# A change to a kernel

A Trainium2 kernel in raw Bass. Each change is traced through the code before it is run; then its result is given, and at the end why.

## The inputs

From the reference program:

~~~python
D_MODEL = 1024
BATCH = 1
SEQ = 256
DEPTH = 1
DN_HEADS = 4
DN_HEAD_DIM = 128
DN_WIDTH = DN_HEADS * DN_HEAD_DIM
DN_CONV = 4
DN_CHUNK = 64
MB_HEADS = 8
MB_HEAD_DIM = 64
MB_WIDTH = MB_HEADS * MB_HEAD_DIM
MB_BLOCK = 256
MB_TOPK = 3
MB_QCHUNK = 32
N_BRANCH = 2
IN_COLS = 4 * DN_WIDTH + 2 * DN_HEADS + 4 * MB_WIDTH + N_BRANCH * D_MODEL
NORM_EPS = 1e-6
LRU_W = 256
LRU_BLOCKS = 4
LRU_BLOCK_W = LRU_W // LRU_BLOCKS
LRU_C = 8.0
CONV_W = 4
MLSTM_HEADS = 4
MLSTM_HEAD_DIM = 64
MLSTM_W = MLSTM_HEADS * MLSTM_HEAD_DIM
MLSTM_CHUNK = 64
SB_HEADS = 4
SB_HEAD_DIM = 64
SB_W = SB_HEADS * SB_HEAD_DIM
SB_BLOCK = 128
FF = ((8 * D_MODEL // 3 + 255) // 256) * 256
EPS = 1e-6
SPLIT_SIZES = (LRU_W, LRU_W, 2 * MLSTM_W, MLSTM_W, MLSTM_W, MLSTM_HEADS, MLSTM_HEADS,
               SB_W, SB_W, SB_W, D_MODEL, D_MODEL, D_MODEL)
IN_COLS_2 = sum(SPLIT_SIZES)
GRID_W = 64
N_MEM = 256
HEAD_DIM = 64
NA_HEADS = 6
NA_WIDTH = NA_HEADS * HEAD_DIM
NA_WIN_ROWS = 8
NA_WIN_COLS = 16
def setup_inputs(seed=0):
    out = dict(first_inputs(seed))
    for name, value in second_inputs(seed + 1).items():
        if name != "x":
            out[name + "_2"] = value
    for name, value in third_inputs(seed + 2).items():
        if name != "x":
            out[name + "_3"] = value
    return out
def setup_inputs(seed=0):
    import zlib
    import numpy as np
    out = dict(_drawn_inputs(seed))
    spreads = {}
    factors = {'g_pre': 3.109,
     'g_post': 3.6,
     'dn_norm_g': 3.835,
     'norm_mix_g_2': 2.998,
     'lru_ba_2': 8.0,
     'lru_bx_2': 8.0,
     'mlstm_ig_b_2': 31.297,
     'norm_mix_g_3': 3.825,
     'norm_mem_g_3': 26.001,
     'na_rpb_3': 35.48,
     'rw_mu_w_3': 33.098,
     'rw_w2_3': 8.598,
     'rw_a0_3': 3.324,
     'rw_k_k_3': 43.4,
     'rw_k_a_3': 4.801,
     'rw_ln_g_3': 45.096,
     'rw_ln_b_3': 43.984,
     'norm_ffn_g_3': 23.167,
     'norm_final_g_3': 8.112,
     'norm_ffn_g_2': 5.696}
    for name, (base, spread) in spreads.items():
        noise = np.random.default_rng([zlib.crc32(name.encode()), seed]).standard_normal(out[name].shape)
        drawn = base * np.exp(spread * noise) if base else spread * noise
        out[name] = jnp.asarray(drawn.astype(out[name].dtype))
    for name, factor in factors.items():
        out[name] = (out[name] * factor).astype(out[name].dtype)
    return out
~~~

## The kernel

This version passes the check below. Parts that the changes do not touch are left out, as marked.

~~~python
from collections import Counter
from contextlib import ExitStack
import concourse.bass as bass
from concourse import mybir
import numpy as np
F32 = mybir.dt.float32
ALU = mybir.AluOpType
ACT = mybir.ActivationFunctionType
AX_X = mybir.AxisListType.X
P = 128
S = 256
TT = S // P
D = 1024
DC = D // P
BANK = 512
TILE = 512
RING = 6
SLOT = DC * TILE
PAD = 4
# ... lines 20 to 27 left out
FF = ((8 * D // 3 + 255) // 256) * 256
FFC = FF // P
NA_H, RW_H, MEM_H, HD = 6, 6, 4, 64
RW_W = RW_H * HD
RW_M = RW_H * 2 * TT
GRID = 64
NA_ROWS, NA_COLS = 8, 16
EXP, CAP, EFF = 16, 2 * S // 16, 2 * D
# ... lines 36 to 99 left out
        self.engine, self.sem, self.n = engine, sem, 0
# ... lines 101 to 111 left out
        self.ring = sb("ring", RING * SLOT)
        self.chan = sb("chan", 20, CHW)
        self.tok = sb("tok", TT * 3840)
        self.xs = sb("xs", TT, D)
        self.small = sb("small", TT, 16)
        self.x = sb("x", TT, D)
        self.xn = sb("xn", TT, D)
        self.hT = sb("hT", DC, S)
# ... lines 120 to 127 left out
        self.ps = ctx.enter_context(nc.psum_tensor("ps", [P, 8, BANK], F32))
        def sem(name):
            return ctx.enter_context(nc.semaphore(name))
        self.sem = sem
# ... lines 132 to 134 left out
        self.w_landed = [sem(f"w_landed{u}") for u in range(RING)]
        self.tile_done = [sem(f"tile_done{u}") for u in range(RING)]
        self.psum_free = [sem(f"psum_free{u}") for u in range(2)]
# ... lines 138 to 140 left out
        self.products = sem("products")
        self.vectors = sem("vectors")
# ... lines 143 to 145 left out
        self.count = {"products": 0, "vectors": 0, "activations": 0, "pools": 0, "loads": 0}
# ... lines 147 to 150 left out
    def tokens(self, width):
        return self.tok[:, 0:TT * width].rearrange("p (t n) -> p t n", t=TT)
# ... lines 153 to 160 left out
    def const(self, name):
        at, n = self.places[name]
        return self.constants[:, at:at + n]
# ... lines 164 to 166 left out
    def starts(self):
        return self.count["products"], self.count["vectors"], self.count["activations"]
    def advance(self, **steps):
        for name, n in steps.items():
            self.count[name] += n
# ... lines 172 to 184 left out
    for slot, before, dst, src in loads:
        sp.wait_ge(k.tile_done[slot], before + 1)
        sp.dma_start(dst, src).then_inc(k.w_landed[slot], 16)
def each_tile(engine, n, first_slot, body, skip=0):
    if n // 2 > skip // 2:
        with engine.Fori(skip // 2, n // 2) as i:
            for u in range(2):
                body(i, u, (first_slot + u) % 2)
    if n % 2 and skip < n:
        body(n // 2, 0, first_slot)
# ... lines 195 to 197 left out
        for part in parts:
# ... lines 199 to 207 left out
        for part in parts:
            part["skip"] = min(early, part["tiles"])
            assert part["skip"] in (0, 2, part["tiles"])
            early -= part["skip"]
    def tile(self, part, n, slot):
        dst = self.k.ring[:, slot * SLOT:(slot + 1) * SLOT].rearrange("p (c n) -> p c n", n=TILE)
        return dst[:, 0:self.chunks, 0:part["width"]], part["w"](n)
    def ahead(self):
        loads = []
        for part in self.parts:
# ... lines 218 to 221 left out
def project(k, hT, stream, narrow=None, vector=None, between=None, sync=None, gpsimd=None, ahead=()):
    nc = k.nc
    chunks = stream.chunks
    p0, v0, a0 = k.starts()
# ... lines 226 to 233 left out
    with nc.Block() as block:
        @block.sync
        def _(sp):
            if sync:
                sync(sp)
            for n, part in enumerate(stream.parts):
                beside(n, "sync", sp)
                def load(i, u, slot):
                    dst, src = stream.tile(part, 2 * i + u, slot)
                    sp.wait_ge(k.tile_done[slot], i + (part["start"][slot] + 1))
                    sp.dma_start(dst, src).then_inc(k.w_landed[slot], 16)
# ... lines 245 to 247 left out
        def _(pe):
            for index, part in enumerate(stream.parts):
                if narrow and index == 1:
                    w, out, n, landed = narrow
# ... lines 252 to 259 left out
                src = part.get("src", hT)
                def multiply(i, u, slot):
                    wt = k.ring[:, slot * SLOT:(slot + 1) * SLOT].rearrange("p (c n) -> p c n", n=TILE)
                    pe.wait_ge(k.w_landed[slot], i * 16 + 16 * (part["start"][slot] + 1))
                    pe.wait_ge(k.psum_free[slot], i + (part["copied"][slot] + 1))
                    if part["channel_major"]:
                        for n in range(width // P):
                            for c in range(chunks):
                                last = nc.tensor.matmul(k.ps[:, 2 * slot + n // 2, (n % 2) * S:(n % 2 + 1) * S],
                                                        wt[:, c, n * P:(n + 1) * P], src[:, c, 0:S],
                                                        start=c == 0, stop=c == chunks - 1)
                    else:
                        for t in range(TT):
                            for c in range(chunks):
                                last = nc.tensor.matmul(k.ps[:, 2 * slot + t, 0:width], src[:, c, t * P:(t + 1) * P],
                                                        wt[:, c, 0:width], start=c == 0, stop=c == chunks - 1)
                    last.then_inc(k.tile_done[slot], 1)
# ... lines 277 to 286 left out
                def copy(i, u, slot):
                    act.wait_ge(k.tile_done[slot], i + (part["start"][slot] + 2))
                    for b, n in copies(part):
                        last = nc.scalar.activation(part["out"](2 * i + u, b), shaped(k.ps[:, 2 * slot + b, 0:n], part),
                                                    part.get("func", ACT.Copy), scale=part.get("scale", 1.0))
                    last.then_inc(k.psum_free[slot], 1)
# ... lines 293 to 302 left out
    k.advance(products=1 if narrow else 0, activations=1 if narrow else 0)
def wait_copied(k, dve, part):
    first, n = part["first_slot"], part["tiles"]
    for slot, m in ((first, (n + 1) // 2), (1 - first, n // 2)):
# ... lines 307 to 311 left out
    def tile(n):
        return w[0, :, bass.ds(n * width + first, width)].rearrange("(c p) n -> p c n", p=P)
# ... lines 314 to 326 left out
def tok_part(k, w, col, width, tiles, rows, at, func=ACT.Copy):
    return {"w": columns(w, col, width), "width": width, "tiles": tiles, "channel_major": False,
            "out": to_tok(k, rows, at, width), "func": func}
def gate_part(k, w, col, tiles, gate, chunk=0):
# ... lines 331 to 343 left out
        for half in range(2):
# ... lines 345 to 348 left out
        self.rows = k.xs
        self.mixed = k.xn[:, :, :].rearrange("p t n -> p (t n)").rearrange("p (c s) -> p c s", s=S)
        self.before = self.STEPS if earlier else Counter()
# ... lines 352 to 355 left out
        self.turned, self.hT_act, self.hT_dve = (m.turned, m.hT_act, m.hT_dve) if m else [k.sem(f"{name}_{what}") for what in ("turned", "hT_act", "hT_dve")]
# ... lines 357 to 377 left out
                    last = nc.tensor.matmul(k.ps[:, i % 4, n * S:(n + 1) * S], w[:, c, (2 * p + n) * P:(2 * p + n + 1) * P], br["rows"](c),
                                            start=c == 0, stop=c == br["chunks"] - 1)
# ... lines 380 to 382 left out
                last.then_inc(k.tile_done[br["slot"]], 1)
def merge_branches(k, dve, m):
    nc = k.nc
    for p in range(DC // 2):
        pair = slice(2 * p, 2 * p + 2)
        for b, br in enumerate(m.branches):
# ... lines 389 to 394 left out
                dve.wait_ge(k.tile_done[br["slot"]], br["before"] + 2)
            sums = k.ps[:, i % 4, :].rearrange("p (c s) -> p c s", s=S)
            gate = br["gate"][:, pair, :]
# ... lines 398 to 410 left out
    slot, before = m.out[c // 4]
# ... lines 412 to 422 left out
        last = k.nc.tensor.transpose(k.ps[:, 4 + 2 * t + c // 4, c % 4 * P:(c % 4 + 1) * P], m.rows[:, t, c * P:(c + 1) * P], k.const("ident"))
# ... lines 424 to 428 left out
        last = k.nc.scalar.activation(k.hT[:, c, t * P:(t + 1) * P], k.ps[:, 4 + 2 * t, c * P:(c + 1) * P], ACT.Copy, scale=gain(c))
# ... lines 430 to 433 left out
        last = k.nc.vector.tensor_scalar(k.hT[:, c, t * P:(t + 1) * P], k.ps[:, 5 + 2 * t, (c - DC // 2) * P:(c - DC // 2 + 1) * P], gain(c), None, ALU.mult)
# ... lines 435 to 437 left out
        self.sums, self.half, self.root, self.rstd = [k.stat[:, 8 * n:8 * n + 8] for n in range(4)]
# ... lines 439 to 442 left out
def first_merge(k, m, tiles, ahead):
    nc = k.nc
    st = MergeStats(k)
    gate, gain = k.tok[:, 1536:1536 + D], k.tok[:, 2560:2560 + D]
# ... lines 447 to 459 left out
            issue(k, sp, [tile["load"] for tile in tiles])
# ... lines 461 to 484 left out
                pe.wait_ge(k.w_landed[tile["slot"]], 16 * (tile["before"] + 1))
# ... lines 486 to 494 left out
            project_rows(mixed_tile, 2, 1, range(DC)).then_inc(k.tile_done[mixed_tile["slot"]], 1)
            project_rows(narrow_tile, 3, 1, range(DC)).then_inc(k.tile_done[narrow_tile["slot"]], 1)
# ... lines 497 to 544 left out
                    act.wait_ge(k.tile_done[mixed_tile["slot"]], mixed_tile["before"] + 2)
# ... lines 546 to 549 left out
                    act.wait_ge(k.tile_done[narrow_tile["slot"]], narrow_tile["before"] + 2)
# ... lines 551 to 605 left out
def convolve(k, dve, first, chunks, weights, dst):
    nc = k.nc
    for tap in range(4):
        for c in range(chunks):
            src = k.chan[:, first + c, PAD - 3 + tap:PAD - 3 + tap + S]
# ... lines 611 to 616 left out
class GateFill:
# ... lines 618 to 622 left out
        for w, gate in tiles:
# ... lines 624 to 630 left out
        for i, (slot, before, gate) in enumerate(self.tiles):
# ... lines 632 to 645 left out
    def copy(self, k, act, unit):
        slot, before, gate = self.tiles[unit // 2]
        if unit % 2 == 0:
            act.wait_ge(self.done, unit // 2 + 1)
        else:
            act.wait_ge(k.tile_done[slot], before + 2)
        pair = slice(unit % 2 * 2, unit % 2 * 2 + 2)
        k.nc.scalar.activation(gate[:, pair, :], k.ps[:, unit % 4, :].rearrange("p (c s) -> p c s", s=S), ACT.Sigmoid).then_inc(self.read, 1)
# ... lines 654 to 662 left out
        before = 4 * (n - 1)
# ... lines 664 to 673 left out
    before = 4 * 5
# ... lines 675 to 685 left out
def invert_vector(k, dve, A_t, A21_t, X, Y, U, whole, whole_done):
# ... lines 687 to 690 left out
    def sums(bank, at=0):
        return k.ps[:, bank, at:at + 256].rearrange("p (m n) -> p m n", m=4)
    for n in range(1, 6):
        before = 4 * (n - 1)
# ... lines 695 to 701 left out
    before = 4 * 5
# ... lines 703 to 724 left out
    for half in range(2):
# ... lines 726 to 745 left out
def head(k, x, ahead):
    nc = k.nc
    early, late = parameter_loads(k)
    rstd, sums = k.stat[:, 0:TT], k.stat[:, TT:2 * TT]
    rows = k.tok[:, 0:2 * D]
    cw = condition(k)
    turned_bank = (4, 5, 7, 0)
    p0, v0, a0 = k.starts()
# ... lines 754 to 777 left out
            nc.tensor.transpose(k.ps[:, 6, P:2 * P], k.param_rows[:, 0, :], k.const("ident")).then_inc(k.products, 1)
# ... lines 779 to 792 left out
                        last = nc.tensor.transpose(chunk(c)[:, t * P:(t + 1) * P], k.xn[:, t, c * P:(c + 1) * P], k.const("ident"))
# ... lines 794 to 848 left out
    k.advance(pools=1, products=DC // 2 + 2, vectors=2 + TT + MOD_TILES // 2, activations=2 + MOD_TILES // 2)
# ... lines 850 to 855 left out
        self.tok = self.take(2 * TT * 512)
# ... lines 857 to 863 left out
        self.beta, self.g, self.g_neg, self.G, self.eG, self.eGr, self.t1, self.t2 = [k.stat[:, 8 * n:8 * n + 8] for n in range(8)]
        self.ea, self.G_neg = k.stat[:, 64:68], k.stat[:, 72:80]
def delta_inputs(k, s, parts):
# ... lines 867 to 872 left out
    p0, v0, a0 = k.starts()
    p0, a0 = p0 + 1, a0 + 1
# ... lines 875 to 884 left out
    post_gate_landed, post_gate_done = [k.sem(f"post_gate_{what}") for what in ("landed", "done")]
    def sync(sp):
        for dst, src in late:
# ... lines 888 to 913 left out
        nc.vector.tensor_tensor(diag, over(k.const("ident"), 8), along(s.G, P), ALU.mult).then_inc(k.vectors, 1)
# ... lines 915 to 962 left out
        nc.tensor.transpose(k.ps[:, 5, 0:P], k.param_rows[:, 1, :], k.const("ident"))
# ... lines 964 to 972 left out
        def copy(act):
            act.wait_ge(post_gate_done, n + 1)
            nc.scalar.copy(post_gate_rows(k)[:, n * TILE:(n + 1) * TILE], k.ps[:, 6 + n, :])
# ... lines 976 to 991 left out
                nc.tensor.transpose(k.ps[:, 4 + t, h * P:(h + 1) * P], qkv[:, 4 + h, t * P:(t + 1) * P], k.const("ident"))
                last = nc.tensor.transpose(k.ps[:, 6 + t, h * P:(h + 1) * P], qkv[:, 8 + h, t * P:(t + 1) * P], k.const("ident"))
# ... lines 994 to 1017 left out
def delta_and_attention(k, s, fill, qT, kT, v, scale, mask, gate, out, yT, ahead):
# ... lines 1019 to 1032 left out
    half = MB_H // 2
# ... lines 1034 to 1042 left out
    def sums(u):
# ... lines 1044 to 1052 left out
    turned, copied, mixed, finished = [k.sem(f"moba_{what}") for what in ("turned", "copied", "mixed", "finished")]
    y_turned, zeroed = k.sem("first_y_turned"), k.sem("delta_zeroed")
    with nc.Block() as block:
# ... lines 1056 to 1063 left out
        def _(pe):
            more = fill.products(k, pe)
# ... lines 1066 to 1069 left out
                last = nc.tensor.transpose(k.ps[:, 4 + n // 4, (n % 4) * P:(n % 4 + 1) * P], A(n), k.const("ident"))
# ... lines 1071 to 1139 left out
                        last = nc.tensor.transpose(k.ps[:, bank + c // 2, c % 2 * S + t * P:c % 2 * S + (t + 1) * P], src[:, t, c * P:(c + 1) * P], k.const("ident"))
# ... lines 1141 to 1241 left out
        def _(act):
# ... lines 1243 to 1245 left out
            def copy(u):
                act.wait_ge(turned, u + 1)
                n = keys(u) // P * half * P
                b = turned_bank[u]
                nc.scalar.copy(probs_t[u], k.ps[:, b:b + n // BANK, :].rearrange("p b n -> p (b n)")).then_inc(copied, 1)
# ... lines 1251 to 1256 left out
            nc.scalar.activation(s.t1, s.t1, ACT.Sqrt, bias=k.const("eps"), scale=1.0 / DN_D).then_inc(out_root, 1)
# ... lines 1258 to 1273 left out
def first_layer(k, x):
    nc, w = k.nc, k.ins["w_in"]
    k.tiles[0:MOD_TILES] = [1] * MOD_TILES
    rows = k.tokens(1536)
    stream = Stream(k, [
# ... lines 1279 to 1288 left out
    project(k, k.hT, stream, narrow=(k.narrow_w[:, 0:64].rearrange("p (c n) -> p c n", n=8), k.small[:, :, 0:8], 8, 16 * LATE), ahead=fill.loads[0:2], **beside)
# ... lines 1290 to 1300 left out
    stream = second_layer_stream(k)
# ... lines 1302 to 1322 left out
def lru_and_weights(k, s, parts, out):
# ... lines 1324 to 1327 left out
    p0, v0, a0 = k.starts()
# ... lines 1329 to 1336 left out
    def sync(sp):
        sp.wait_ge(k.pools, q0 + 1)
        for n, name in enumerate(("lru_wa_2", "lru_wx_2")):
            for half in range(2):
                q = slice(64 * half, 64 * half + 64)
                src = k.ins[name][0].rearrange("(c r) i j -> r i c j", r=2)[half]
                sp.dma_start(s.gates_w[q, n, :, q], src).then_inc(k.loads, 16)
# ... lines 1344 to 1370 left out
    def rows(act):
# ... lines 1372 to 1379 left out
        nc.scalar.activation(r, k.chan[:, 2:4, PAD:PAD + S], ACT.Gelu_apprx_tanh).then_inc(k.activations, 1)
    def vector(dve):
# ... lines 1382 to 1387 left out
        dve.sem_inc(k.vectors, 1)
        dve.wait_ge(k.activations, SOFTPLUS)
        nc.vector.scalar_tensor_tensor(out=s.f, in0=s.f, scalar=0.0, in1=s.mag, op0=ALU.min, op1=ALU.subtract).then_inc(k.vectors, 1)
# ... lines 1391 to 1396 left out
        nc.vector.tensor_tensor(s.diag, over(k.const("ident"), 8), along(s.rows, P), ALU.mult).then_inc(k.vectors, 1)
        wait_copied(k, dve, parts[1])
        convolve(k, dve, 4, 4, lambda tap, c: k.col("conv_mlstm_w_2", tap * 4 + c), s.qk)
        dve.sem_inc(k.vectors, 1)
# ... lines 1401 to 1427 left out
def memory_and_sticks(k, s, fill, out, yT, m):
# ... lines 1429 to 1432 left out
    W = S + P
# ... lines 1434 to 1444 left out
    lifted, weighed, scored, weights = [k.sem(f"mlstm_{what}") for what in ("lifted", "weighed", "scored", "weights")]
    turned, copied, mixed, finished = [k.sem(f"mlstm_{what}") for what in ("turned", "copied", "mixed", "finished")]
    z_done, z_read, kept, summed, inside, summed_up = [k.sem(f"sticks_{what}") for what in ("z_done", "z_read", "kept", "summed", "inside", "summed_up")]
    passed, exps, sticks_done, y_copied, y_turned = [k.sem(f"sticks_{what}") for what in ("passed", "exps", "done", "y_copied", "y_turned")]
    with nc.Block() as block:
        @block.sync
        def _(sp):
            issue(k, sp, m.loads[2:3])
            sp.dma_start(*m.loads[1][2:]).then_inc(m.branches[1]["landed"], 16)
# ... lines 1454 to 1456 left out
        def _(pe):
            more = fill.products(k, pe)
# ... lines 1459 to 1468 left out
            def turn_weights(t):
                pe.wait_ge(weights, t + 1)
# ... lines 1471 to 1473 left out
                last.then_inc(turned, 1)
# ... lines 1475 to 1486 left out
            def sums(g):
# ... lines 1488 to 1495 left out
            def values(g):
                pe.wait_ge(exps, g + 1)
                for n, h in enumerate((2 * g, 2 * g + 1)):
# ... lines 1499 to 1502 left out
                    last = nc.tensor.matmul(k.ps[:, 4 + 2 * g, d], z[:, h, S:W], v(1, h), start=False, stop=True)
                last.then_inc(sticks_done, 1)
            def turn_y(bank, src):
                for c in range(2):
                    for t in range(TT):
                        last = nc.tensor.transpose(k.ps[:, bank, c * S + t * P:c * S + (t + 1) * P], src[:, t, c * P:(c + 1) * P], k.const("ident"))
# ... lines 1509 to 1525 left out
            sums(0)
# ... lines 1527 to 1530 left out
            sums(1)
# ... lines 1532 to 1539 left out
        def _(dve):
            for t in range(TT):
# ... lines 1542 to 1544 left out
                nc.vector.tensor_tensor(w_s[t], w_s[t], along(mu[t], (t + 1) * P), ALU.subtract).then_inc(lifted, 1)
            for t in range(TT):
# ... lines 1547 to 1553 left out
                last.then_inc(weights, 1)
                dve.wait_ge(weights, t + 1)
# ... lines 1556 to 1565 left out
            def read_sticks(g):
                dve.wait_ge(z_done, g + 1)
                k.vchain(nc.vector.tensor_scalar(z[:, pair(g)], k.ps[:, 4 + 2 * g:6 + 2 * g, 0:W], SB_D ** -0.5, None, ALU.mult))
                softplus_vector(k, dve, z[:, pair(g)], mag[:, pair(g)]).then_inc(z_read, 1)
            def keep(g):
# ... lines 1571 to 1573 left out
                nc.vector.tensor_tensor(sp_[:, pair(g), S:W], sp_[:, pair(g), S:W], over(k.const("upper_strict"), 2), ALU.mult).then_inc(inside, 1)
            def pass_on(g):
                dve.wait_ge(summed, g + 1)
                k.vchain(nc.vector.tensor_tensor(z[:, pair(g)], z[:, pair(g)], k.ps[:, 4 + 2 * g:6 + 2 * g, 0:W], ALU.subtract))
                nc.vector.tensor_tensor(z[:, pair(g), 0:P], z[:, pair(g), 0:P], over(k.const("neg_not_upper_strict"), 2), ALU.add)
                nc.vector.tensor_tensor(z[:, pair(g), S:W], z[:, pair(g), S:W], over(k.const("neg_not_upper_strict"), 2), ALU.add).then_inc(passed, 1)
# ... lines 1580 to 1595 left out
        def _(act):
# ... lines 1597 to 1600 left out
            def copy(t):
                act.wait_ge(turned, t + 1)
                nc.scalar.copy(w_t[t].rearrange("p j h q -> p (j h q)"), k.ps[:, turned_bank[t]:turned_bank[t] + t + 1, :].rearrange("p b n -> p (b n)")).then_inc(copied, 1)
# ... lines 1604 to 1608 left out
                nc.scalar.activation(z[:, pair(g)], z[:, pair(g)], ACT.Exp).then_inc(exps, 1)
            weigh(0)
            weigh(1)
            copy(0)
            fill.copy(k, act, 0)
            copy(1)
            fill.copy(k, act, 1)
            softplus(0)
            fill.copy(k, act, 2)
            softplus(1)
            fill.copy(k, act, 3)
            exponential(0)
            act.wait_ge(y_turned, 1)
            nc.scalar.copy(yT[:, 0:2, :], k.ps[:, 5, :].rearrange("p (c s) -> p c s", s=S))
            fill.copy(k, act, 4)
            exponential(1)
            fill.copy(k, act, 5)
            fill.copy(k, act, 6)
            fill.copy(k, act, 7)
def ffn_slot(k, slot):
    return k.ring[:, slot * SLOT:(slot + 1) * SLOT].rearrange("p (g c n) -> p g c n", g=2, n=S)
def ffn_part(k):
    w = k.ins["w_ffn_in_2"][0].rearrange("(c p) (g n) -> p g c n", p=P, g=2)
    return {"w": lambda n: w[:, :, :, bass.ds(n * S, S)], "width": 2 * S, "tiles": FF // S}
class FfnStream(Stream):
    def tile(self, part, n, slot):
        return ffn_slot(self.k, slot), part["w"](n)
def gated_ffn(k, dst, stream, early, ahead):
# ... lines 1637 to 1681 stand in the diff
        for slot, first, n in ((2, 0, 4), (3, 4, 4), (4, 8, 4), (5, 12, 4), (0, 16, 4), (1, 20, 2)):
            before = k.claim(slot)
            self.tiles.append((slot, before, first, n))
            w = k.ins["w_ffn_out_2"][0][first * P:(first + n) * P, :].rearrange("(c p) n -> p c n", p=P)
            self.loads.append((slot, before, k.slot(slot, D)[:, 0:n, :], w))
        self.early, self.late = self.loads[0:4], self.loads[4:6]
        self.out_done, self.added, self.scaled, self.stats_ready, self.twice_ready, self.weighed = [
            k.sem(f"ffn_{what}") for what in ("out_done", "added", "scaled", "stats_ready", "twice_ready", "weighed")]
        self.normed, self.turned, self.hT_act, self.hT_dve = [k.sem(f"ffn_{what}") for what in ("normed", "turned", "hT_act", "hT_dve")]
        self.gain_landed = k.sem("ffn_gain_landed")
        self.before = Counter()
        self.rows = k.xn
    def wait_out(self, k, engine, t, h):
        if (t, h) == (1, 1):
            slot, before, _, _ = self.tiles[3]
            engine.wait_ge(k.tile_done[slot], before + 2)
        else:
            engine.wait_ge(self.out_done, self.before["out_done"] + 2 * t + h + 1)
    def tile_of(self, c):
        return next(tile for tile in self.tiles if tile[2] <= c < tile[2] + tile[3])
def ffn_out(k, f, act_t, first, ahead):
    nc = k.nc
    st = MergeStats(k)
    at = FFC * S + 2 * BANK
    gain = k.tok[:, at:at + D]
    gain_of = lambda c: k.col("norm_mix_g_3", c)
    first_done = k.sem("third_first_done")
    q = st.half
    def cols(h):
        return slice(h * BANK, (h + 1) * BANK)
    with nc.Block() as block:
        @block.sync
        def _(sp):
            sp.dma_start(gain, k.ins["final_norm_g_2"].partition_broadcast(P)).then_inc(f.gain_landed, 16)
            issue(k, sp, ahead)
            issue(k, sp, [first["load"]])
        @block.tensor
        def _(pe):
            def product(t, h, c, order):
                slot, before, at_c, n = f.tile_of(c)
                if (t, h) == (0, 0) and c == at_c:
                    pe.wait_ge(k.w_landed[slot], 16 * (before + 1))
                return nc.tensor.matmul(k.ps[:, 4 + 2 * t + h, :], act_t[:, c * S + t * P:c * S + (t + 1) * P], k.slot(slot, D)[:, c - at_c, cols(h)],
                                        start=c == order[0], stop=c == order[-1])
            order = list(range(FFC))
# ... lines 1727 to 1732 left out
            for c in order[0:16]:
# ... lines 1734 to 1736 left out
                if c == at_c + n - 1 and slot in (0, 1, 2, 3):
                    last.then_inc(k.tile_done[slot], 1)
# ... lines 1739 to 1741 left out
            for c in order[16:22]:
# ... lines 1743 to 1745 left out
                if c in (11, 15):
                    last.then_inc(k.tile_done[f.tile_of(c)[0]], 1)
            def project_rows(bank, t, chunks):
                for c in chunks:
                    last = nc.tensor.matmul(k.ps[:, bank, 0:first["width"]], k.hT[:, c, t * P:(t + 1) * P], k.slot(first["slot"], TILE)[:, c, 0:first["width"]],
                                            start=c == 0, stop=c == DC - 1)
                return last
            pe.wait_ge(k.w_landed[first["slot"]], 16 * (first["before"] + 1))
# ... lines 1754 to 1759 left out
            project_rows(1, 1, range(DC)).then_inc(k.tile_done[first["slot"]], 1)
        @block.vector
        def _(dve):
            dve.wait_ge(f.gain_landed, 16)
            for t in range(TT):
                for h in range(2):
# ... lines 1766 to 1768 left out
                    nc.vector.tensor_tensor(k.xs[:, t, cols(h)], k.x[:, t, cols(h)], gain[:, cols(h)], ALU.mult).then_inc(f.scaled, 1)
# ... lines 1770 to 1778 left out
                nc.vector.tensor_scalar(k.xn[:, t, :], k.xs[:, t, :], r_next, None, ALU.mult).then_inc(f.normed, 1)
                nc.vector.tensor_scalar(k.x[:, t, :], k.xs[:, t, :], r, None, ALU.mult)
                turned_vector(k, dve, f, t, gain_of)
        @block.scalar
        def _(act):
            k.achain(nc.scalar.activation(st.half[:, 7:8], k.const("eps"), ACT.Sqrt))
            for t in range(TT):
                for h in range(2):
                    act.wait_ge(f.added, 2 * t + h + 1)
                    k.achain(nc.scalar.activation(k.ps[:, 2, :], k.x[:, t, cols(h)], ACT.Square, accum_out=st.sums[:, 2 * t + h:2 * t + h + 1]))
# ... lines 1789 to 1791 left out
                for h in range(2):
                    act.wait_ge(f.scaled, 2 * t + h + 1)
                    k.achain(nc.scalar.activation(k.ps[:, 3, :], k.xs[:, t, cols(h)], ACT.Square, accum_out=st.sums[:, 4 + 2 * t + h:5 + 2 * t + h]))
                nc.scalar.activation(q[:, TT + t:TT + t + 1], st.sums[:, 4 + 2 * t:5 + 2 * t], ACT.Identity, bias=st.sums[:, 5 + 2 * t:6 + 2 * t]).then_inc(f.weighed, 1)
# ... lines 1796 to 1798 left out
            rows = k.tokens(768)
            for t in range(TT):
                if t == 0:
                    act.wait_ge(first_done, 1)
                else:
                    act.wait_ge(k.tile_done[first["slot"]], first["before"] + 2)
                nc.scalar.copy(rows[:, t, 0:first["width"]], k.ps[:, t, 0:first["width"]])
def second_layer_first_tiles(k):
# ... lines 1807 to 1811 left out
    return [
        {"slot": mixed_slot, "before": mixed_before, "width": 2 * S,
         "load": (mixed_slot, mixed_before, k.slot(mixed_slot, TILE)[:, :, 0:S], cols(1024, S)),
         "other_half": (k.slot(mixed_slot, TILE)[:, :, S:2 * S], cols(2056, S))},
        {"slot": narrow_slot, "before": narrow_before, "width": S + 8,
         "load": (narrow_slot, narrow_before, k.slot(narrow_slot, TILE)[:, :, 0:S + 8], cols(1280, S + 8))},
# ... lines 1818 to 1826 left out
def second_layer(k, stream):
# ... lines 1828 to 1834 left out
    m = Merge(k, "second", [{"rows": lambda c, n=n: k.chan[:, (0, 4, 6)[n] + c, PAD:PAD + S], "w": k.ins[name][0], "chunks": 2,
                             "gate": k.gates(3, n), **({"at": 2 * D, "landed": k.sem("second_b_landed")} if n == 1 else {})} for n, name in enumerate(names)],
# ... lines 1837 to 1840 left out
    stream = FfnStream(k, [ffn_part(k)])
# ... lines 1842 to 1845 left out
    stream = third_layer_stream(k)
    ffn_out(k, f, act, first, stream.ahead())
    return stream
def load_bias(k, sp, tiles, landed):
# ... lines 1850 to 1852 left out
    for r in range(n_rows):
        at = GRID * (1 - r % 2)
        for i in range(n_rows):
            first = (NA_ROWS - 1 - r + i) * cols + NA_COLS - 1 - (GRID - 1)
            src = bass.AP(tensor=rpb.tensor, offset=rpb.offset + first, ap=[[1, GRID], [rows * cols, NA_H], [1, GRID]])
            sp.dma_start(tiles[r // 2][at:at + GRID, :, i * GRID:(i + 1) * GRID], src).then_inc(landed, 16)
class RwkvScratch:
    def __init__(self, k):
# ... lines 1861 to 1877 left out
        W = RW_M * 64
# ... lines 1879 to 1900 left out
def rwkv_inputs(k, s, shifted_parts):
# ... lines 1902 to 1906 left out
    p0, v0, a0 = k.starts()
# ... lines 1908 to 1913 left out
    mem_landed, mem_summed, mem_normed, mem_turned, mem_ready = [k.sem(f"mem_{what}") for what in ("landed", "summed", "normed", "turned", "ready")]
# ... lines 1915 to 1942 left out
    def vector(dve):
# ... lines 1944 to 1949 left out
        for d in range(2):
            mix(6, 9, d, 0)
            for n in range(9):
                dst = (r, kt, v)[n // 3][:, 3 * d + n % 3, :]
# ... lines 1954 to 1957 left out
        for d in range(2):
            mix(15, 1, d, 9 * d)
            dst = lat[:, d, :]
# ... lines 1961 to 1963 left out
        dve.sem_inc(k.vectors, 1)
# ... lines 1965 to 1974 left out
        nc.vector.tensor_tensor(decay, L, w_log, ALU.subtract).then_inc(k.vectors, 1)
# ... lines 1976 to 1984 left out
        dve.sem_inc(k.vectors, 1)
# ... lines 1986 to 1990 left out
        dve.sem_inc(k.vectors, 1)
# ... lines 1992 to 1998 left out
    def latent(act):
# ... lines 2000 to 2002 left out
        act.sem_inc(k.activations, 1)
# ... lines 2004 to 2016 left out
    def sigmoids(dst, bias, t):
        def read(act):
# ... lines 2019 to 2021 left out
            nc.scalar.copy(k.tokens(768)[:, t, RW_W:2 * RW_W], k.ps[:, 7, 0:RW_W]).then_inc(k.activations, 1)
        return read
    def sums(pe):
# ... lines 2025 to 2033 left out
    def decays(act):
# ... lines 2035 to 2041 left out
        act.sem_inc(k.activations, 1)
# ... lines 2043 to 2049 left out
def rwkv(k, s, fill, out):
# ... lines 2051 to 2057 left out
    xn = out.rearrange("p t n -> p (t n)")
# ... lines 2059 to 2065 left out
    p0, v0, a0 = k.starts()
    with nc.Block() as block:
        @block.tensor
        def _(pe):
            for n, (lhs, rhs) in enumerate(kinds):
                if n >= 2:
                    pe.wait_ge(k.vectors, v0 + n - 1)
# ... lines 2073 to 2116 left out
    p0, v0, a0 = k.starts()
    with nc.Block() as block:
        @block.tensor
        def _(pe):
# ... lines 2121 to 2136 left out
            def block_products(bank, lhs, rhs, g, lhs_cols, rhs_cols, rows, to):
                for m in range(8):
                    for j in range(2):
                        q, dst = slice(64 * j + rows, 64 * j + rows + 32), slice(64 * j + to, 64 * j + to + 32)
# ... lines 2141 to 2175 left out
    p0, v0, a0 = k.starts()
# ... lines 2177 to 2269 left out
def group_norm_and_attentions(k, s, fill, out, branch_loads):
# ... lines 2271 to 2277 left out
    scored, shifted, probs, turned, copied, mixed, finished = [k.sem(f"third_{what}") for what in (
        "scored", "shifted", "probs", "probs_turned", "probs_copied", "mixed", "finished")]
    y_turned, y_copied, gains_landed = k.sem("third_y_turned"), k.sem("third_y_copied"), k.sem("rwkv_gains_landed")
    def chan(chunk, h):
# ... lines 2282 to 2286 left out
    def tile(u):
        return u % LOCAL // 2
    def sums(u):
# ... lines 2290 to 2299 left out
    with nc.Block() as block:
# ... lines 2301 to 2310 left out
        def _(pe):
            more = fill.products(k, pe)
# ... lines 2313 to 2498 left out
            def copy(u):
                act.wait_ge(turned, u + 1)
                n = TT * half(u) * P
                nc.scalar.copy(s.probs_t[u % 2][:, 0:n], k.ps[:, bank(u):bank(u) + 2, :].rearrange("p b n -> p (b n)")[:, 0:n]).then_inc(copied, 1)
# ... lines 2503 to 2528 left out
class Annex:
    def __init__(self, k, tiles):
        chan = k.chan[:, :, :].rearrange("p c s -> p (c s)")[:, 0:SLOT]
# ... lines 2532 to 2535 left out
    def load(self, sp, q):
        sp.dma_start(self.places[q], self.tiles[q](0)).then_inc(self.landed[q], 16)
# ... lines 2538 to 2546 left out
def third_merge_and_experts(k, m, ahead, tiles, annex, out):
    nc = k.nc
    tok = k.tok
# ... lines 2550 to 2561 left out
    LOGITS, AFFINITY, PLACES, JUNK = 4, 6, 7, 2
    n_tiles = len(tiles)
# ... lines 2564 to 2567 left out
    def load(sp, e, q, u, before):
        sp.wait_ge(k.tile_done[u], before)
        sp.sem_inc(refills, 1)
        sp.dma_start(k.ring[:, u * SLOT:(u + 1) * SLOT], tiles[q](e)).then_inc(k.w_landed[u], 16)
    hT = k.hT[:, :, :].rearrange("p c s -> p (c s)")
    xn = k.xn[:, :, :].rearrange("p t n -> p (t n)")
# ... lines 2574 to 2581 left out
    GATHERED = Y + 1
# ... lines 2583 to 2586 left out
    silu, hidden, turned, act_ready = k.sem("silu"), k.sem("hidden"), k.sem("turned"), k.sem("act_ready")
# ... lines 2588 to 2590 left out
    p0, v0, a0 = k.starts()
# ... lines 2592 to 2611 left out
    with nc.Block() as block:
# ... lines 2613 to 2655 left out
        def _(pe):
# ... lines 2657 to 2721 left out
            def landed(e, q, opening):
                if opening and q in annex.places:
                    pe.wait_ge(annex.landed[q], 16)
                    return
                u, turn_of_ring = ring_place(q, opening)
                pe.wait_ge(k.w_landed[u], e * (16 * first) + 16 * (base[u] + 1 + turn_of_ring))
# ... lines 2728 to 2794 left out
        def _(act):
            def gate(e, opening=False):
                tile_is_done(act, e, last_gate, opening)
                act.wait_ge(hidden, e + 1)
                nc.scalar.activation(gated, k.ps[:, GATE, :], ACT.Silu).then_inc(silu, 1)
# ... lines 2800 to 2827 left out
        def _(dve):
            def tokens(n, chunks=slice(0, DC), bank=GATHERED):
                dve.wait_ge(gathered, n + 1)
                rows = k.ps[:, bank, 0:DC * CAP].rearrange("p (c n) -> p c n", c=DC)
                nc.vector.tensor_tensor(xe[:, chunks, :], rows[:, chunks, :], along(k.row_gain[:, chunks], CAP), ALU.mult).then_inc(xe_ready, 1)
# ... lines 2833 to 2835 left out
            def up(e, opening=False):
                dve.wait_ge(silu, e + 2)
                dve.wait_ge(turned, e + 1)
                tile_is_done(dve, e, last_up, opening)
                nc.vector.tensor_tensor(hidden_rows, gated, k.ps[:, UP, :], ALU.mult).then_inc(hidden, 1)
# ... lines 2841 to 2846 left out
            def shift(t):
                sums = k.ps[:, LOGITS + t, 0:EXP]
# ... lines 2849 to 2873 left out
            for n in range(CAP // 8):
                src = k.ps[0:EXP, AFFINITY, 0:S] if n == 0 else work
# ... lines 2876 to 2986 left out
~~~

## The check

Each version is built for the chip and then run in the instruction-level simulator with its race detector on. The run must end, and the outputs must be finite and agree with the reference within bounds. A version can fail by a data race, a semaphore race, a deadlock, NaN or inf, wrong values, a read of memory that it has not written, or a refusal by the build. The simulator fills memory that was never written with NaN and refuses most reads of bytes that still belong to an earlier tile.

## Change 1, to the kernel above

~~~diff
--- before.py
+++ after.py
@@ -1637,45 +1637,196 @@
     nc = k.nc
     part, = stream.parts
     n_tiles, first, start, free = part["tiles"], part["first_slot"], part["start"], part["copied"]
-    half = k.tok[:, FFC * S:FFC * S + 2 * BANK].rearrange("p (u n) -> p u n", u=2)
-    silu_done = [k.sem(f"silu_done{u}") for u in range(2)]
+    half_dc, W = DC // 2, S
+    sums = k.xn[:, :, :].rearrange("p t n -> p (t n)").rearrange("p (s c n) -> p s c n", s=4, c=half_dc)
+    weights = k.chan[:, :, :].rearrange("p c s -> p (c s)")[:, 0:SLOT].rearrange("p (s c n) -> p s c n", s=4, c=half_dc)
+    rows = [k.xs[:, :, :].rearrange("p t n -> p (t n)").rearrange("p (b n) -> p b n", n=W),
+            k.tok[:, FFC * S:FFC * S + 8 * W].rearrange("p (b n) -> p b n", n=W)]
+    P1, U2, U3, P5, GATE0, GATE1, UP0, UP1 = range(8)
+    products = {name: n for n, name in enumerate(("p1", "p2", "p5", "p6", "p3", "p7", "p4"))}
+    vectors = {name: n for n, name in enumerate(("c11", "t1", "t2", "c12", "t3", "c22", "act0", "t4", "act1"))}
+    activations = {name: n for n, name in enumerate(("p1", "p5", "gate0", "u2", "u3", "gate1"))}
+    p0, v0, a0 = k.starts()
+    OPENING = 8
+    turned = k.sem("ffn_act_turned")
+    def product_done(engine, n, name):
+        engine.wait_ge(k.products, p0 + len(products) * n + products[name] + 1)
+    def vector_done(engine, n, name):
+        engine.wait_ge(k.vectors, v0 + OPENING + len(vectors) * n + vectors[name] + 1)
+    def opening_done(engine, count):
+        engine.wait_ge(k.vectors, v0 + count)
+    def weight_sum_done(engine, n, name):
+        if n == 0:
+            opening_done(engine, {"t1": 1, "t2": 3, "t4": 6, "t3": 7}[name])
+        else:
+            vector_done(engine, n - 1, name)
+    def activation_done(engine, n, name):
+        engine.wait_ge(k.activations, a0 + len(activations) * n + activations[name] + 1)
+    def slot_of(n):
+        return (first + n) % 2
+    def landed(engine, n):
+        engine.wait_ge(k.w_landed[slot_of(n)], 16 * (start[slot_of(n)] + n // 2 + 1))
+    def turned_copied(engine, n):
+        engine.wait_ge(k.psum_free[slot_of(n)], free[slot_of(n)] + n // 2 + 2)
+    def raw(n, g, kh):
+        return ffn_slot(k, slot_of(n))[:, g, kh * half_dc:(kh + 1) * half_dc, :]
+    def tokens(t, kh):
+        return k.hT[:, kh * half_dc:(kh + 1) * half_dc, t * P:(t + 1) * P]
+    def buffer(n, which):
+        return rows[n % 2][:, which, :]
+    def chain_sums(n):
+        return k.ps[:, 3 * (n % 2), 0:W]
+    def up_sums(n):
+        return k.ps[:, 3 * (n % 2) + 1, 0:W]
+    def gate_sums(n):
+        return k.ps[:, 3 * (n % 2) + 2, 0:W]
+    def turn_bank(n):
+        return 6 + n % 2
     with nc.Block() as block:
         @block.sync
         def _(sp):
-            def load(i, u, slot):
-                dst, src = stream.tile(part, 2 * i + u, slot)
-                sp.wait_ge(k.tile_done[slot], i + (start[slot] + 1))
-                sp.dma_start(dst, src).then_inc(k.w_landed[slot], 16)
-            each_tile(sp, n_tiles, first, load, skip=part["skip"])
+            for n in range(part["skip"], n_tiles):
+                slot = slot_of(n)
+                dst_n, src = stream.tile(part, n, slot)
+                sp.wait_ge(k.tile_done[slot], start[slot] + n // 2 + 1)
+                sp.dma_start(dst_n, src).then_inc(k.w_landed[slot], 16)
             issue(k, sp, ahead)
         @block.tensor
         def _(pe):
-            def multiply(i, u, slot):
-                w = ffn_slot(k, slot)
-                pe.wait_ge(k.w_landed[slot], i * 16 + 16 * (start[slot] + 1))
-                pe.wait_ge(k.psum_free[slot], i + (free[slot] + 1))
-                for g in range(2):
-                    for n in range(2):
-                        for c in range(DC):
-                            last = nc.tensor.matmul(k.ps[:, 2 * slot + g, n * S:(n + 1) * S], w[:, g, c, n * P:(n + 1) * P],
-                                                    k.hT[:, c, :], start=c == 0, stop=c == DC - 1)
-                last.then_inc(k.tile_done[slot], 1)
-            each_tile(pe, n_tiles, first, multiply)
+            def multiply(out, rows_of, weights_of, fresh):
+                for c in range(half_dc):
+                    last = nc.tensor.matmul(out, rows_of[:, c, :], weights_of[:, c, :], start=fresh and c == 0, stop=c == half_dc - 1, skip_group_check=True)
+                return last
+            def turn(n):
+                if n >= 2:
+                    turned_copied(pe, n - 2)
+                for t, name in ((0, "act0"), (1, "act1")):
+                    vector_done(pe, n, name)
+                    for h in range(2):
+                        last = nc.tensor.transpose(k.ps[:, turn_bank(n), h * S + t * P:h * S + (t + 1) * P], buffer(n, (UP0, UP1)[t])[:, h * P:(h + 1) * P], k.const("ident"))
+                last.then_inc(turned, 1)
+            for n in range(n_tiles):
+                landed(pe, n)
+                if n >= 2:
+                    activation_done(pe, n - 2, "gate1")
+                multiply(chain_sums(n), tokens(0, 0), raw(n, 0, 0), True).then_inc(k.products, 1)
+                if n >= 2:
+                    vector_done(pe, n - 2, "c11")
+                multiply(gate_sums(n), tokens(0, 1), raw(n, 0, 1), True).then_inc(k.products, 1)
+                if n == 0:
+                    opening_done(pe, 2)
+                if n >= 2:
+                    vector_done(pe, n - 2, "c12")
+                weight_sum_done(pe, n, "t1")
+                multiply(up_sums(n), sums[:, 0], weights[:, 0], True).then_inc(k.products, 1)
+                if n == 0:
+                    opening_done(pe, 4)
+                weight_sum_done(pe, n, "t2")
+                activation_done(pe, n, "p1")
+                multiply(chain_sums(n), sums[:, 1], weights[:, 1], False).then_inc(k.products, 1)
+                weight_sum_done(pe, n, "t4")
+                activation_done(pe, n, "p5")
+                last = multiply(up_sums(n), sums[:, 3], raw(n, 1, 1), False)
+                last.then_inc(k.products, 1)
+                if n == 0:
+                    opening_done(pe, OPENING)
+                weight_sum_done(pe, n, "t3")
+                pe.sem_inc(k.tile_done[slot_of(n)], 1)
+                activation_done(pe, n, "u2")
+                multiply(chain_sums(n), sums[:, 2], weights[:, 2], False).then_inc(k.products, 1)
+                if n >= 1:
+                    turn(n - 1)
+                activation_done(pe, n, "u3")
+                multiply(chain_sums(n), tokens(1, 1), weights[:, 3], False).then_inc(k.products, 1)
+            turn(n_tiles - 1)
         @block.scalar
         def _(act):
             issue(k, act, early)
-            def gate(i, u, slot):
-                act.wait_ge(k.tile_done[slot], i + (start[slot] + 2))
-                act.wait_ge(k.psum_free[slot], i + (free[slot] + 1))
-                nc.scalar.activation(half[:, slot, :], k.ps[:, 2 * slot, :], ACT.Silu).then_inc(silu_done[slot], 1)
-            each_tile(act, n_tiles, first, gate)
+            def copy(n, dst_n, src, name):
+                product_done(act, n, name)
+                nc.scalar.copy(dst_n, src).then_inc(k.activations, 1)
+            def turned_copy(n):
+                act.wait_ge(turned, n + 1)
+                nc.scalar.copy(dst[:, 2 * S * n:2 * S * (n + 1)], k.ps[:, turn_bank(n), :]).then_inc(k.psum_free[slot_of(n)], 1)
+            for n in range(n_tiles):
+                if n >= 2:
+                    vector_done(act, n - 2, "act1")
+                copy(n, buffer(n, P1), chain_sums(n), "p1")
+                copy(n, buffer(n, P5), up_sums(n), "p5")
+                vector_done(act, n, "c11")
+                nc.scalar.activation(buffer(n, GATE0), buffer(n, GATE0), ACT.Silu).then_inc(k.activations, 1)
+                copy(n, buffer(n, U2), chain_sums(n), "p6")
+                copy(n, buffer(n, U3), chain_sums(n), "p7")
+                if n >= 1:
+                    turned_copy(n - 1)
+                product_done(act, n, "p4")
+                nc.scalar.activation(buffer(n, GATE1), chain_sums(n), ACT.Silu).then_inc(k.activations, 1)
+            turned_copy(n_tiles - 1)
         @block.vector
         def _(dve):
-            def up(i, u, slot):
-                dve.wait_ge(silu_done[slot], i + 1)
-                nc.vector.tensor_tensor(dst[:, bass.ds(i * (4 * S) + 2 * S * u, 2 * S)], half[:, slot, :], k.ps[:, 2 * slot + 1, :], ALU.mult)\
-                    .then_inc(k.psum_free[slot], 1)
-            each_tile(dve, n_tiles, first, up)
+            def add(out, a, b, op=ALU.add):
+                nc.vector.tensor_tensor(out, a, b, op).then_inc(k.vectors, 1)
+            def weight_sums(n, name):
+                if name == "t1":
+                    landed(dve, n)
+                    add(weights[:, 0], raw(n, 1, 0), raw(n, 0, 0), ALU.subtract)
+                elif name == "t2":
+                    weight_sum_done(dve, n, "t1")
+                    add(weights[:, 1], raw(n, 1, 1), weights[:, 0], ALU.subtract)
+                elif name == "t3":
+                    add(weights[:, 2], raw(n, 1, 1), raw(n, 1, 0), ALU.subtract)
+                else:
+                    weight_sum_done(dve, n, "t2")
+                    add(weights[:, 3], raw(n, 0, 1), weights[:, 1], ALU.subtract)
+            weight_sums(0, "t1")
+            add(sums[:, 0], tokens(1, 0), tokens(1, 1))
+            weight_sums(0, "t2")
+            opening_done(dve, 2)
+            add(sums[:, 1], sums[:, 0], tokens(0, 0), ALU.subtract)
+            opening_done(dve, 4)
+            add(sums[:, 3], tokens(0, 1), sums[:, 1], ALU.subtract)
+            weight_sums(0, "t4")
+            weight_sums(0, "t3")
+            add(sums[:, 2], tokens(0, 0), tokens(1, 0), ALU.subtract)
+            for n in range(n_tiles):
+                more = n + 1 < n_tiles
+                product_done(dve, n, "p2")
+                activation_done(dve, n, "p1")
+                if n >= 2:
+                    dve.wait_ge(turned, n - 1)
+                add(buffer(n, GATE0), gate_sums(n), buffer(n, P1))
+                product_done(dve, n, "p5")
+                if more:
+                    weight_sums(n + 1, "t1")
+                else:
+                    dve.sem_inc(k.vectors, 1)
+                product_done(dve, n, "p6")
+                if more:
+                    weight_sums(n + 1, "t2")
+                else:
+                    dve.sem_inc(k.vectors, 1)
+                product_done(dve, n, "p3")
+                activation_done(dve, n, "u2")
+                add(buffer(n, UP0), up_sums(n), buffer(n, U2))
+                product_done(dve, n, "p7")
+                if more:
+                    weight_sums(n + 1, "t3")
+                else:
+                    dve.sem_inc(k.vectors, 1)
+                activation_done(dve, n, "u3")
+                add(buffer(n, UP1), buffer(n, U3), buffer(n, P5))
+                activation_done(dve, n, "gate0")
+                vector_done(dve, n, "c12")
+                add(buffer(n, UP0), buffer(n, GATE0), buffer(n, UP0), ALU.mult)
+                product_done(dve, n, "p4")
+                if more:
+                    weight_sums(n + 1, "t4")
+                else:
+                    dve.sem_inc(k.vectors, 1)
+                activation_done(dve, n, "gate1")
+                vector_done(dve, n, "c22")
+                add(buffer(n, UP1), buffer(n, GATE1), buffer(n, UP1), ALU.mult)
+    k.advance(products=len(products) * n_tiles, vectors=OPENING + len(vectors) * n_tiles, activations=len(activations) * n_tiles)
 class FfnOut:
     def __init__(self, k):
         self.tiles, self.loads = [], []
~~~

### Trace

1. Hunk inventory, one hunk in `gated_ffn`. It removes `half`, `silu_done` and the `each_tile` loops. It adds `sums` in `k.xn`, `weights` in `k.chan`, `rows` in `k.xs` and the tail of `k.tok`. PSUM banks become 0..2 or 3..5 for the sums and 6 or 7 for the turn. Counters are `products`, `vectors`, `activations` and `turned`. `tile_done` is now raised by `pe.sem_inc`, and `psum_free` by the scalar copy.

2. Sizes. FF = 2816, FFC = 22, so `n_tiles` = 11. The slice `FFC * S:FFC * S + 8 * W` is 5632:7680, and `tok` holds 2 x 3840 = 7680, so it fits exactly. `xs` and `xn` each hold 2048 = 8 x 256 = 4 x 4 x 128. `weights` needs 4096; `chan` has 20 rows of width CHW, at least PAD + S given the slices used, so at least 5200. Each `raw` is [P, 4, 256] and each `tokens` is [P, 4, 128].

3. Could the new areas hold live data? `ffn_out` places `gain` at 6656:7680, inside the new `rows[1]`, but its DMA is issued in the next Block. The old PE read `k.hT` with no wait on its producers, so Blocks do separate phases. Whether the left-out third layer wants zero pads in `chan` is not visible; no fault can be claimed there.

4. Algebra. With A(t,kh) = tokens and B(kh,g) = raw: S1 = A21+A22, S2 = S1-A11, S3 = A11-A21, S4 = A12-S2; T1 = B12-B11, T2 = B22-T1, T3 = B22-B12, and `weights[:, 3]` = B21-T2. The chain runs P1, +S2T2, +S3T3, +A22(B21-T2), which ends as C21. `up_sums` is S1T1, +S4B22, and adding U2 gives C12. U3+P5 gives C22, and P1+P2 gives C11. All four blocks are right.

5. Layout of `dst`. The turn writes `h * S + t * P`, and the copy lands at `2 * S * n`; chunk 2n+h, token t*P is what `ffn_out` reads as `c * S + t * P`. It matches.

6. PSUM accumulation. Only P1, P2 and P5 pass `fresh`, each alone in its bank (0/2/1 for even n, 3/5/4 for odd). The PSUM page of the Trainium skill has later matmuls without the first flag add where bits are set, and allows a synchronised read mid-group. P6 waits "p1", P7 waits "u2", P4 waits "u3", P3 waits "p5". Bank reuse at n+2 waits "gate1", "c11" and "c12". Each vector add has at most one PSUM input.

7. Counter orders. PE issues p1, p2, p5, p6, p3, p7, p4, as the dict says. ACT issues p1, p5, gate0, u2, u3, gate1. DVE issues c11, t1, t2, c12, t3, c22, act0, t4, act1. Opening: t1=1, S1=2, t2=3, S2=4, S4=5, t4=6, t3=7, S3=8, agreeing with `weight_sum_done`.

8. Buffer reuse. At n = 2 ACT waits act1(0) before rewriting P1; DVE waits `turned` >= 1 before the UP0/UP1 rewrites. t1(n+1) waits p5(n), t2 waits p6, t3 waits p7, t4 waits p4, so the matmuls are finished with each weight sum. DVE's own earlier reads of `weights` are covered by its waits on its own counter, for example t2's wait on t1.

9. Deadlock? Middle trip n = 5: PE's turn(4) needs act1(4), which needs gate1(4). ACT reaches gate1(4) after turned_copy(3), whose turn(3) PE issued before P4 of tile 4. DVE's t1(6) needs the load of tile 6, freed by `tile_done` of tile 4. No cycle. Last trip: t1..t4 become `sem_inc`, so the count is still 107, matching `advance`.

10. Slot release. Who reads `raw(n)`? PE in P1, P2, P3; DVE in t1..t4. The release is `pe.sem_inc(k.tile_done[slot_of(n)], 1)`, directly preceded by `last = multiply(up_sums(n), sums[:, 3], raw(n, 1, 1), False)`, `last.then_inc(k.products, 1)` and a wait on t3. The DVE reads are covered: for n = 0 by counts 7 and 8, for n >= 1 by vectors of tile n-1.

11. Does anything cover P3 itself? Before, `last.then_inc(k.tile_done[slot], 1)` rode on the matmul. Now the increment is a separate instruction. The PSUM page of the Trainium skill says semaphore operations run on the sequencer, which waits only for earlier instructions to be dispatched, so a trailing increment is no completion signal. The t3 wait between them is already met for n >= 1, since t4(n) comes later on DVE and was waited before P3. For n = 0, values 7 and 8 come from DVE work that does not depend on P3. No `product_done` for "p3" stands on PE.

12. Follow it: tile 0, slot s. P3 is issued reading group 1, chunks 4..7 of slot s. `tile_done[s]` can rise to start+2 while those four matmuls stream. If `skip` is at most 2, SP's wait for n = 2, `start[slot] + n // 2 + 1` = start+2, passes, and its DMA rewrites the slot. The next PE wait, "u2", comes after the increment and orders nothing for SP. For tile 9 the `ahead` load of slot 0 meets the same gap. P3's read and the DMA's write are unordered.

13. The same weakness on DVE in the last trip. At n = 10, c11 increments `vectors` on completion; then `product_done(dve, n, "p5")` and `dve.sem_inc(k.vectors, 1)`. p5 does not depend on c11, so the bare increment may land first and meet ACT's `vector_done(act, n, "c11")` early. That is a semaphore race, met ten trips later. The printed `dve.sem_inc` after `convolve` rests on left-out lines, so it settles nothing either way.

14. Weighing. The arithmetic, counts, sizes and PSUM handover close. What stays open is the slot release: a bare increment on PE does not follow P3's completion, and the load of the tile two later overwrites P3's operand. It is met from the first refill, before the last-trip counter race. The forecast is a data race on the ring slot; the doubt is whether the simulator treats a bare increment as following the engine's earlier work.

Verdict before the run: it fails with a data race (chance of passing: 42 in 100).

### Result

The version failed with a data race.

~~~text
RaceCondition: Single-core race (core 0)
WRITE(ring) without proper synchronization with prior op READ(ring) which is PE instruction #1482, but this WRITE is only synchronized with PE instructions through #1477. The current op is SDMA packets on HWDGE queue of SP (qSPDynamicHW) engines 0,1,2,3,4,5,6,7,8,9,10,11,12,13,14,15 (#70 on engine 0).
Prior Instruction I-2914 :  PE Matmult wait:S[activations]>=16 out=[dt.float32@ps_set+512:[[4096, 128], [1, 256]]] in=[dt.float32@ring_set+7168:[[24576, 128], [1, 256]], dt.float32@xn_set+1536:[[2048, 128], [1, 128]]] start_tensor_calc=False stop_tensor_calc=False tile_size=(128, 128) tile_position=(0, 0) 
Current Instruction I-2867 :  SP DMACopy wait:S[tile_done1]>=15 out=[dt.float32@ring_set+4096:[[24576, 128], [256, 16], [1, 256]]] in=[dt.float32@in_w_ffn_in_2_set+512:[[2816, 256], [720896, 8], [1, 256]]] queue=qSPDynamicHW mode=Copy oob_is_err=True cce_op=AluOpType.bypass single_packet=False ant_dge_precooked=False  update:S[w_landed1]+=16
~~~

## Trying a fix

Steps 11 and 12 found it: the PE read at `ring` 7168 is P3's `raw(n, 1, 1)`, and the SP refill at 4096, waiting `tile_done1` >= 15, follows only a bare increment. P3's completion must precede it. Step 13's slip, likewise before the bare `t3` and `t4` increments, needs waits too.

~~~diff
--- before.py
+++ after.py
@@ -1732,4 +1732,5 @@
                     opening_done(pe, OPENING)
                 weight_sum_done(pe, n, "t3")
+                product_done(pe, n, "p3")
                 pe.sem_inc(k.tile_done[slot_of(n)], 1)
                 activation_done(pe, n, "u2")
@@ -1800,4 +1801,5 @@
                     weight_sums(n + 1, "t1")
                 else:
+                    vector_done(dve, n, "c11")
                     dve.sem_inc(k.vectors, 1)
                 product_done(dve, n, "p6")
@@ -1813,4 +1815,5 @@
                     weight_sums(n + 1, "t3")
                 else:
+                    vector_done(dve, n, "c12")
                     dve.sem_inc(k.vectors, 1)
                 activation_done(dve, n, "u3")
@@ -1823,4 +1826,5 @@
                     weight_sums(n + 1, "t4")
                 else:
+                    vector_done(dve, n, "act0")
                     dve.sem_inc(k.vectors, 1)
                 activation_done(dve, n, "gate1")
~~~

`product_done(pe, n, "p3")` waits for an increment already issued by PE, so it cannot deadlock, and the t3 and t4 waits already cover the DVE reads of the slot. The last-trip waits name the newest DVE increment that rides on a computing instruction, and every total stays the same. What remains is a fault hidden behind the first one, most likely a left-out later reader that expects the `chan` pads to be zero. Chance of passing: 73 in 100.

The patched version passed the check.

The run confirms that the patched version passes; it was not run on a chip. The patch cures the slot release. PE now holds P7 back until P3 completes, which gives up issuing P7 behind P3. The three DVE waits, at t1, t3 and t4 of the last trip, were never tested alone, so they are not proven. The forecast's doubt about the `chan` pads was a guess at left-out lines, and the passing run does not settle it: it shows only that the outputs agree with the reference within bounds.

## Why change 1 failed

The rule is from the PSUM page of the Trainium skill: a semaphore increment issued as its own sequencer instruction does not by itself, with no wait or drain before it, follow completion of the engine work before it. In the original kernel `last.then_inc(k.tile_done[slot], 1)` sat on the last matmul reading the slot, so the count itself meant completion. On a chip the refill is equally unordered; actual corruption depends on timing and was not run.

The trace in hindsight. The forecast was right. Steps 10 to 12 decided it, and they hold. The recount gives 8 + 9 x 11 = 107 vectors, and the `tok` and `weights` sizes hold.

The result settles the doubt of step 14: the checker does not let a bare PE increment cover an earlier matmul with no wait or drain before the increment that covers that matmul. It also settles that tile 2 is loaded in this block, which step 12 left as a condition on `skip`, since the source offset 512 is 2 x 256. Step 13's DVE counter race was not reached by the failing run. The patched version puts waits before those increments, but no run had the PE repair without them, so no run shows that race. Step 3 rested on left-out lines for `chan`; the patched version passed with `weights` still there.

To carry over. When a change turns a slot release from an increment on the last reading matmul into a separate `sem_inc`, check what orders the increment after that matmul's completion; waits on other engines' unrelated work do not.
